# A change to a kernel

A Trainium2 kernel in raw Bass. Each change is traced through the code before it is run; then its result is given, and at the end why.

## The inputs

From the reference program:

~~~python
D_MODEL = 1024
BATCH = 1
SEQ = 256
DEPTH = 1
DEC_BATCH = 1
DEC_SEQ = 512
PAST_LEN = 128
DIFF_HEADS = 4
DIFF_HEAD_DIM = 64
DIFF_WIDTH = DIFF_HEADS * 2 * DIFF_HEAD_DIM
NA_HEADS = 8
NA_HEAD_DIM = 64
NA_WIDTH = NA_HEADS * NA_HEAD_DIM
GRID_W = 64
NA_WIN_ROWS = 8
NA_WIN_COLS = 16
NA_QCB = NA_WIN_COLS
NA_KCB = 2 * NA_WIN_COLS
NA_NCB = GRID_W // NA_QCB
GATE_WIDTH = 2 * D_MODEL
IN_SPLITS = [DIFF_WIDTH, 2 * DIFF_WIDTH, 3 * DIFF_WIDTH, 3 * DIFF_WIDTH + NA_WIDTH, 3 * DIFF_WIDTH + 2 * NA_WIDTH, 3 * DIFF_WIDTH + 3 * NA_WIDTH]
IN_WIDTH = 3 * DIFF_WIDTH + 3 * NA_WIDTH + GATE_WIDTH
T5_BUCKETS = 32
T5_MAX_DIST = 128
Q_BLOCK = 128
N_EXPERTS = 16
EXPERT_FF = 2816
CAPACITY_FACTOR = 2
EPS = 1e-6
kernel_name = "hybrid_diffattn_natten_ec_encoder"
_drawn_inputs = setup_inputs
def setup_inputs(seed: int = 0) -> dict:
    key = jax.random.key(seed)
    ks = jax.random.split(key, 24)
    f32 = jnp.float32
    def nrm(k, shape, scale):
        return scale * jax.random.normal(k, shape, f32)
    def gain(k, shape):
        return 1.0 + 0.02 * jax.random.normal(k, shape, f32)
    return {
        "x_prompt": nrm(ks[0], (BATCH, SEQ, D_MODEL), 1.0),
        "x_sample": nrm(ks[1], (DEC_BATCH, DEC_SEQ, D_MODEL), 1.0),
        "norm1_g": gain(ks[2], (DEPTH, D_MODEL)),
        "w_in": nrm(ks[3], (DEPTH, D_MODEL, IN_WIDTH), D_MODEL ** -0.5),
        "diff_q_norm": gain(ks[4], (DEPTH, DIFF_HEAD_DIM)),
        "diff_k_norm": gain(ks[5], (DEPTH, DIFF_HEAD_DIM)),
        "lambda_q1": nrm(ks[6], (DEPTH, DIFF_HEAD_DIM), 0.1),
        "lambda_k1": nrm(ks[7], (DEPTH, DIFF_HEAD_DIM), 0.1),
        "lambda_q2": nrm(ks[8], (DEPTH, DIFF_HEAD_DIM), 0.1),
        "lambda_k2": nrm(ks[9], (DEPTH, DIFF_HEAD_DIM), 0.1),
        "diff_subln_g": gain(ks[10], (DEPTH, 2 * DIFF_HEAD_DIM)),
        "rel_bias": nrm(ks[11], (T5_BUCKETS, DIFF_HEADS), 0.2),
        "na_q_norm": gain(ks[12], (DEPTH, NA_HEAD_DIM)),
        "na_k_norm": gain(ks[13], (DEPTH, NA_HEAD_DIM)),
        "na_rpb": nrm(ks[14], (DEPTH, NA_HEADS, 2 * NA_WIN_ROWS - 1, 2 * NA_WIN_COLS - 1), 0.2),
        "w_branch_diff": nrm(ks[15], (DEPTH, DIFF_WIDTH, D_MODEL), DIFF_WIDTH ** -0.5),
        "w_branch_na": nrm(ks[16], (DEPTH, NA_WIDTH, D_MODEL), NA_WIDTH ** -0.5),
        "w_out": nrm(ks[17], (DEPTH, D_MODEL, D_MODEL), D_MODEL ** -0.5),
        "norm2_g": gain(ks[18], (DEPTH, D_MODEL)),
        "w_router": nrm(ks[19], (DEPTH, D_MODEL, N_EXPERTS), D_MODEL ** -0.5),
        "w_expert_gate": nrm(ks[20], (DEPTH, N_EXPERTS, D_MODEL, EXPERT_FF), D_MODEL ** -0.5),
        "w_expert_up": nrm(ks[21], (DEPTH, N_EXPERTS, D_MODEL, EXPERT_FF), D_MODEL ** -0.5),
        "w_expert_down": nrm(ks[22], (DEPTH, N_EXPERTS, EXPERT_FF, D_MODEL), EXPERT_FF ** -0.5),
    }
def setup_inputs(seed=0):
    import zlib
    import numpy as np
    out = dict(_drawn_inputs(seed))
    spreads = {}
    factors = {'norm1_g': 2.838,
     'diff_q_norm': 4.521,
     'diff_k_norm': 3.909,
     'lambda_q1': 3.732,
     'lambda_k2': 8.0,
     'diff_subln_g': 4.205,
     'na_q_norm': 8.0,
     'na_k_norm': 8.0,
     'na_rpb': 2.69,
     'norm2_g': 3.677}
    for name, (base, spread) in spreads.items():
        noise = np.random.default_rng([zlib.crc32(name.encode()), seed]).standard_normal(out[name].shape)
        drawn = base * np.exp(spread * noise) if base else spread * noise
        out[name] = __import__('jax').numpy.asarray(drawn.astype(out[name].dtype))
    for name, factor in factors.items():
        out[name] = (out[name] * factor).astype(out[name].dtype)
    return out
~~~

## The kernel

This version passes the check below. Parts that the changes do not touch are left out, as marked.

~~~python
import math
from contextlib import ExitStack
import concourse.bass as bass
from concourse import mybir
P = 128
D = 1024
SP_, SS = 256, 512
N = SP_ + SS
NT = N // P
KD = D // P
HW = 512
FF = 2816
E = 16
HF = FF // 2
QF = FF // 4
QC = QF // 2
FT = HF // P
CP, CS = 2 * SP_ // E, 2 * SS // E
CAP = CP + CS
EPS = 1e-6
LAM0 = 0.8 - 0.6 * math.exp(0.0)
BW = 896
NA_ROWS = 15
GROUPS = [(0, 2), (2, 4)]
# ... lines 25 to 28 left out
ALU = mybir.AluOpType
ACT = mybir.ActivationFunctionType
AX = mybir.AxisListType
C_ID, C_MASK, C_TOK, C_SLOT, C_POW = 0, 128, 192, 198, 262
C_W = C_POW + 64
UNIT = 4 * 512
CHUNKS = []
for _stage, _kinds in (("pd", ("q", "k", "v")), ("pn", ("q", "k", "v")),
                       ("g", ("gate_d0", "br_d0", "gate_d1", "br_d1", "gate_n0", "br_n0", "gate_n1", "br_n1")),
                       ("o", ("out0", "out1"))):
    for _kind in _kinds:
        _at = CHUNKS[-1][2] + CHUNKS[-1][3] if CHUNKS else 0
        CHUNKS.append((_stage, _kind, _at, 1 if _kind[:2] == "br" else 2))
UNITS = CHUNKS[-1][2] + CHUNKS[-1][3]
START_EARLY = 5
XU = []
for _q in range(4):
    XU += [("gate", _q, 0), ("gate", _q, 1)]
    if _q == 2:
        XU += [("down", 0, _c) for _c in range(4)]
    XU += [("up", _q, 0), ("up", _q, 1)]
XU += [("down", 1, _c) for _c in range(4)]
NXU = len(XU)
XUNIT = 3 * D
DT = [(0, 2), (2, 3), (5, 3), (8, 3)]
HR = [(0, 5), (5, 3), (8, 3)]
RAWS, SPLITS = 4, 3
def after(kind, part, c=1):
    return XU.index((kind, part, c))
MISC = {after("gate", 1): [("hidden", 0)], after("gate", 2, 0): [("hidden", 1)], after("gate", 2): [("hidden", 2)],
        after("gate", 3, 0): [("hidden", 3)], after("up", 3): [("tokens", 0)],
        after("down", 1, 0): [("hidden", 4)], after("down", 1, 1): [("hidden", 5), ("tokens", 1)]}
for _j, _w in enumerate([_w for _w in range(2, NXU) if _w not in MISC][:12]):
    MISC[_w] = [("scatter", _j)]
USES = [(w, m) for w in sorted(MISC) for m in MISC[w]]
NU = len(USES)
PRE = 2
NH_ = sum(m[0] != "scatter" for _, m in USES)
def use_no(kind, i):
    return [m for _, m in USES].index((kind, i))
def encoder(nc, x_prompt, x_sample, norm1_g, w_in, diff_q_norm, diff_k_norm, lambda_q1, lambda_k1, lambda_q2,
            lambda_k2, diff_subln_g, rel_bias, na_q_norm, na_k_norm, na_rpb, w_branch_diff, w_branch_na, w_out,
            norm2_g, w_router, w_expert_gate, w_expert_up, w_expert_down, consts, t5_onehot, y_prompt, y_sample):
    ctx = ExitStack()
    with ctx:
        BASE = -(-nc.sbuf_base // 64) * 64
        def at(name, off, cols, parts=P, dt=F32):
            return nc.alloc_sbuf_tensor_at(name, [parts, cols], dt, offset=BASE + 4 * off)[:, :]
        def sem(name):
            return ctx.enter_context(nc.semaphore(name))
# ... lines 79 to 89 left out
        hTh = at("hT_high", 7104, 6144, dt=F32R).rearrange("p (k n) -> p k n", k=KD)
        hTl = at("hT_low", 13248, 6144, dt=F32R).rearrange("p (k n) -> p k n", k=KD)
# ... lines 92 to 95 left out
        kT = [at(f"kT{r}", off, 3072).rearrange("p (c n) -> p c n", c=4) for r, off in enumerate((34752, 49280))]
# ... lines 97 to 105 left out
        t5b = at("t5b", 44992, 1024, 4)
        t5t = at("t5t", 47808, 4, 32)
        napad = at("napad", 47872, 128, 120)
        t5h = at("t5h", 48000, 1024, 32)
        lamv = at("lamv", 49024, 256).rearrange("p (v d) -> p v d", v=4)
# ... lines 111 to 119 left out
        G = at("G", 27072, 4 * E * 64, dt=BF16).rearrange("p (b e s) -> p b e s", b=4, e=E)
        rk = at("rk", 29120, 96).rearrange("p (t e) -> p t e", t=NT)
        R = at("R", 29216, 192).rearrange("p (t e c) -> p t e c", t=NT, c=2)
# ... lines 123 to 155 left out
        gains = small[:, 120:128]
# ... lines 157 to 161 left out
        PS = ctx.enter_context(nc.psum_tensor("PS", [P, 8, 512], F32))
        t5_dram = nc.dram_tensor("t5_dram", [4, 1024], F32, kind="Internal").ap()
        na_dram = nc.dram_tensor("na_dram", [120, 128], F32, kind="Internal").ap()
        t5_rep = nc.dram_tensor("t5_rep", [4, P, 1024], F32, kind="Internal").ap()
        na_rep = nc.dram_tensor("na_rep", [8, 64, NA_ROWS * 128], F32, kind="Internal").ap()
        t_dram = nc.dram_tensor("t_dram", [N, D], F32, kind="Internal").ap()
        s_x = [sem(f"x_loaded{t}") for t in range(NT)]
        s_cst = sem("constants_loaded")
        s_lamv = sem("lambdas_loaded")
        s_tab = sem("tables_loaded")
        s_nz = sem("na_pad_zeroed")
        s_kz = sem("keys_zeroed")
        s_nt = sem("na_table_in_pad")
        s_tm = sem("t5_rows_ready")
        s_tc = sem("t5_rows_in_sbuf")
# ... lines 177 to 187 left out
        w_split = sem("unit_split_ready")
        w_prod = sem("unit_tile_products")
        x_loaded = [sem(f"x_unit_loaded{b}") for b in range(RAWS)]
        x_high = sem("x_unit_high_ready")
# ... lines 192 to 194 left out
        def S(stage, name):
            k = f"{stage}_{name}"
            if k not in sems:
                sems[k] = sem(k)
            return sems[k]
        chain_count = [0]
        def xsrc(a, b, t):
            return a[t * P:(t + 1) * P, :] if t < 2 else b[(t - 2) * P:(t - 1) * P, :]
        def items(heads):
            return [(h, qt, t0, nt) for h in range(heads) for (t0, nt) in GROUPS for qt in range(nt)]
        ATT = {"diff": items(4), "na": items(8)}
        HPI = NT
        def stage_done(eng, k):
            eng.wait_ge(s_pha, k)
            eng.wait_ge(s_phd, k)
        def product_done(eng, chunk, t):
            eng.wait_ge(w_prod, NT * (chunk[2] + chunk[3] - 1) + t + 1)
        OUT = UNITS - 4
        def out_done(eng, t, c):
            eng.wait_ge(w_prod, NT * OUT + 4 * t + 2 * c + 2)
        def split_slot(n):
            return (wh_o[:, n - OUT - 2], wl_o[:, n - OUT - 2]) if n >= OUT + 2 else (wh[:, n % 2], wl[:, n % 2])
        def unit_width(w):
            return DT[XU[w][2]][1] * D if XU[w][0] == "down" else 4 * QF
        block = ctx.enter_context(nc.Block())
        @block.sync
        def _(sp):
            for t in range(NT):
                sp.dma_start(xv[:, t, :], xsrc(x_prompt, x_sample, t)).then_inc(s_x[t], 16)
            def src_of(stage, kind, u):
                if kind[:2] == "br":
                    src, c0 = {"d": w_branch_diff, "n": w_branch_na}[kind[3]], 512 * int(kind[4])
                elif stage == "o":
                    src, c0 = w_out, 512 * int(kind[3])
                elif stage == "g":
                    src, c0 = w_in, 6 * HW + {"d": 0, "n": D}[kind[5]] + 512 * int(kind[6])
                else:
                    src, c0 = w_in, HW * ({"pd": 0, "pn": 3}[stage] + "qkv".index(kind))
                return src[u * 512:(u + 1) * 512, c0:c0 + 512].rearrange("(k p) c -> p k c", p=P)
            for stage, kind, u0, nu in CHUNKS:
                for u in range(u0, u0 + nu):
                    if u >= 2:
                        sp.wait_ge(w_split, u - 1)
                    sp.dma_start(wraw[:, u % 2], src_of(stage, kind, u - u0)).then_inc(w_loaded[u % 2], 16)
                if kind == "out0":
                    sp.wait_ge(S("g", "yn_t"), NT)
                    for t in range(NT):
                        sp.dma_start(xv[:, t, :], xsrc(x_prompt, x_sample, t)).then_inc(s_x[t], 16)
            gate_src = w_expert_gate.rearrange("e (k p) f -> e p k f", p=P)
            up_src = w_expert_up.rearrange("e (k p) f -> e p k f", p=P)
            down_src = w_expert_down.rearrange("e (f p) d -> e p f d", p=P)
            stage_done(sp, 6)
            sp.wait_ge(S("o", "m_t"), 2 * NT)
            with sp.Fori(0, E) as e:
                for w, (kind, q, c) in enumerate(XU):
                    sp.wait_ge(x_split, e * NXU + w + 1)
                    b = w % RAWS
                    if kind == "down":
                        f0, nf = DT[c]
                        src = down_src[e, :, q * FT + f0:q * FT + f0 + nf, :]
                        dst = xraw[:, b, 0:nf * D].rearrange("p (f d) -> p f d", f=nf)
                    else:
                        src = (gate_src if kind == "gate" else up_src)[e, :, 4 * c:4 * c + 4, q * QF:(q + 1) * QF]
                        dst = xraw[:, b, 0:4 * QF].rearrange("p (k f) -> p k f", k=4)
                    sp.dma_start(dst, src).then_inc(x_loaded[b], 16)
            for t in range(NT):
                sp.wait_ge(S("x", "last_added"), 2 * t + 2)
                sp.dma_start(xsrc(y_prompt, y_sample, t), xv[:, t, :]).then_inc(S("x", "stored"), 16)
            sp.wait_ge(S("x", "stored"), 16 * NT)
        @block.gpsimd
        def _(pool):
# ... lines 266 to 269 left out
            def rsqrt(out, in_, w, wait, val, done):
                pool.wait_ge(wait, val)
                nc.gpsimd.tensor_tensor(out, in_, mhalf[:, 0:w], ALU.pow).then_inc(done, 1)
# ... lines 273 to 275 left out
            pool.dma_start(na_dram, napad).then_inc(s_scr, 16)
            pool.wait_ge(s_tc, 1)
            pool.dma_start(t5_dram, t5b).then_inc(s_scr, 16)
            pool.wait_ge(s_scr, 32)
            t5_src = bass.AP(t5_dram.tensor, 0, [[1024, 4], [0, P], [1, 1024]])
# ... lines 281 to 301 left out
            def mask_bias(nh):
                b = nh % 2
                pool.wait_ge(s_b[b], 32 * (nh // 2 - 2) + 64)
                v = bias[:, b, :].rearrange("p (j k) -> p j k", j=14)
                nc.gpsimd.tensor_tensor(v, v, mask.unsqueeze(1).to_broadcast((P, 14, 64)), ALU.add).then_inc(s_bm, 1)
            def norm_rs(stage, jobs, w):
                for j in range(jobs):
                    rsqrt(rs[:, j % 4, 0:w], ss[:, j % 4, 0:w], w, S(stage, "ss"), j + 1, S(stage, "rs"))
# ... lines 310 to 323 left out
            pool.wait_ge(S("o", "m_t"), 2 * NT)
            pool.dma_start(g2b, norm2_g.to_broadcast((P, D))).then_inc(S("rt", "g2"), 16)
            for t in range(NT):
                rsqrt(nrs[:, t:t + 1], nss[:, t:t + 1], 1, S("n2", "ss"), t + 1, S("n2", "rs"))
                pool.wait_ge(S("n2", "hn"), t + 1)
                pool.dma_start(t_dram[t * P:(t + 1) * P, :], tn[:, t % 2, :]).then_inc(S("n2", f"stored{t % 2}"), 16)
            nc.gpsimd.iota(iota_tok, pattern=[[1, N]], base=0, channel_multiplier=0,
                           allow_small_or_imprecise_dtypes=True).then_inc(S("x", "iota"), 1)
            pool.wait_ge(S("n2", "stored0"), 48)
            pool.wait_ge(S("n2", "stored1"), 48)
            pool.wait_ge(S("rt", "tables"), 1)
            for e in range(E + 1):
                if e == 1:
                    pool.wait_ge(S("x", "misc"), PRE)
                elif e > 1:
                    pool.wait_ge(S("x", "misc"), PRE + NU * (e - 2) + use_no("tokens", 1) + 1)
                col = min(e, E - 1) + 1
                pool.indirect_dma_start(xe, None, t_dram, bass.IndirectOffsetOnAxis(ap=idxi[:, col:col + 1], axis=0)
                                        ).then_inc(S("x", "xe"), 16)
            pool.wait_ge(S("x", "xe"), 16 * (E + 1))
        @block.tensor
        def _(pe):
            mm = nc.tensor.matmul
            pe.sem_inc(x_used, SPLITS)
            pe.wait_ge(s_cst, 32)
            pe.wait_ge(s_tab, 32)
            for b in range(2):
                i = mm(PS[0:4, 6 + b, :], t5t, t5h[:, b * 512:(b + 1) * 512], start=True, stop=True)
            i.then_inc(s_tm, 1)
            def split_product(out, sh, sl, mh, ml, first, last):
                mm(out, sh, mh, start=first, stop=False)
                mm(out, sh, ml, start=False, stop=False)
                return mm(out, sl, mh, start=False, stop=last)
            for t in range(NT):
                pe.wait_ge(S("n1", "hn"), t + 1)
                for q in range(2):
                    j = 2 * t + q
                    if j >= 4:
                        pe.wait_ge(S("n1", "tev"), j - 3)
                    for k in range(4):
                        i = nc.tensor.transpose(PS[:, j % 4, k * P:(k + 1) * P],
                                                hn[:, t % 2, (4 * q + k) * P:(4 * q + k + 1) * P], ident)
                    i.then_inc(S("n1", "tr"), 1)
            def transposes(stage, jt, src, done):
                if jt >= 2:
                    pe.wait_ge(S(stage, "tev"), jt - 1)
                for c in range(4):
                    i = nc.tensor.transpose(PS[:, 6 + jt % 2, c * P:(c + 1) * P], src[:, c * P:(c + 1) * P], ident)
                i.then_inc(S(stage, done), 1)
            def chunk_steps(chunks):
                return [(c, u, t) for c in range(len(chunks)) for u in range(chunks[c][3]) for t in range(NT)]
            def chunk_product(chunks, c, u, t, sh, sl, bank_free):
                stage, kind, u0, nu = chunks[c]
                n = u0 + u
                if t == 0:
                    pe.wait_ge(w_split, n + 1)
                if u == 0:
                    bank_free(c, t)
                for k in range(4):
                    i = split_product(PS[:, t, :], sh[:, 4 * u + k, t * P:(t + 1) * P],
                                      sl[:, 4 * u + k, t * P:(t + 1) * P], wh[:, n % 2, k], wl[:, n % 2, k],
                                      u == 0 and k == 0, u == nu - 1 and k == 3)
                i.then_inc(w_prod, 1)
            def after_attention(br, t):
                pe.wait_ge(S(br, "biased" if t < 4 else "aT"), len(ATT[br]))
            def project(stage, before):
                chunks = [c for c in CHUNKS if c[0] == stage]
                steps = chunk_steps(chunks)
                if before is None:
                    stage_done(pe, 1)
                def bank_free(c, t):
                    if c > 0:
                        pe.wait_ge(S(stage, "pused"), NT * (c - 1) + t + 1)
                    elif before is not None:
                        after_attention(before, t)
                done_at, jt = [], 0
                for n, (c, u, t) in enumerate(steps):
                    if before is None or n >= START_EARLY:
                        chunk_product(chunks, c, u, t, hTh, hTl, bank_free)
                    if u == 1 and c < 2:
                        done_at.append(n)
                    while jt < len(done_at) and n >= done_at[jt] + 2:
                        if jt == 0 and before is not None:
                            pe.wait_ge(S(before, "out"), len(ATT[before]))
                        pe.wait_ge(S(stage, "qn"), jt + 1)
                        transposes(stage, jt, qn[:, jt % 2, :], "tr")
                        jt += 1
            def attend(br, stage, following):
                pe.wait_ge(S(stage, "tev"), 2 * NT)
                pe.wait_ge(S(stage, "pused"), 2 * NT + 4)
                chunks = [c for c in CHUNKS if c[0] == following]
                L = ATT[br]
# ... lines 416 to 453 left out
            project("pd", None)
            pe.wait_ge(s_kz, 2)
            attend("diff", "pd", "pn")
            project("pn", "diff")
            attend("na", "pn", "g")
            chunks = [c for c in CHUNKS if c[0] == "g"]
            def g_bank_free(c, t):
                if c > 0:
                    kind = chunks[c - 1][1]
                    pe.wait_ge(S("g", "sig" if kind[:4] == "gate" else "mul"), NT * ((c - 1) // 2) + t + 1)
                else:
                    after_attention("na", t)
            def transpose_merged(j):
                t, q = j % NT, j // NT
                if j == 0:
                    pe.wait_ge(S("g", "tev"), 2 * NT)
                    pe.wait_ge(S("g", "mul"), 3 * NT)
                elif j >= NT:
                    pe.wait_ge(S("g", "mul"), 3 * NT + t + 1)
                if j >= 2:
                    pe.wait_ge(S("o", "tev"), j - 1)
                for k in range(4):
                    i = nc.tensor.transpose(PS[:, 6 + j % 2, k * P:(k + 1) * P],
                                            mm_[:, t, (4 * q + k) * P:(4 * q + k + 1) * P], ident)
                i.then_inc(S("o", "m_t"), 1)
            for n, (c, u, t) in enumerate(chunk_steps(chunks)):
# ... lines 480 to 489 left out
                if kind[:2] == "br" and u == 0 and t == 0:
                    pe.wait_ge(S("g", "tev"), NT if kind[3] == "d" else 2 * NT)
                sh, sl = (yTh, yTl) if kind[:2] == "br" else (hTh, hTl)
                if n >= START_EARLY:
# ... lines 494 to 497 left out
            pe.wait_ge(S("g", "mul"), 3 * NT + 4)
            def out_product(t, c):
                if t >= 2:
                    pe.wait_ge(S("o", "added"), 2 * (t - 2) + c + 1)
                for u in range(2):
                    n = OUT + 2 * c + u
                    if t == 0:
                        pe.wait_ge(w_split, n + 1)
                    if c == 0:
                        pe.wait_ge(S("o", "tev"), u * NT + t + 1)
                    uh, ul = split_slot(n)
                    for k in range(4):
                        i = split_product(PS[:, 2 * (t % 2) + c, :], hTh[:, 4 * u + k, t * P:(t + 1) * P],
                                          hTl[:, 4 * u + k, t * P:(t + 1) * P], uh[:, k], ul[:, k],
                                          u == 0 and k == 0, u == 1 and k == 3)
                    i.then_inc(w_prod, 1)
            def transpose_normed(t):
                pe.wait_ge(S("n2", "hn"), t + 1)
                for q in range(2):
                    j = 2 * t + q
                    if j >= 2:
                        pe.wait_ge(S("n2", "tev"), j - 1)
                    for k in range(4):
                        i = nc.tensor.transpose(PS[:, 4 + q, k * P:(k + 1) * P],
                                                tn[:, t % 2, (4 * q + k) * P:(4 * q + k + 1) * P], ident)
                    i.then_inc(S("n2", "tr"), 1)
            def router_logits(t):
                pe.wait_ge(S("n2", "tev"), 2 * t + 2)
                for k in range(KD):
                    i = mm(PS[:, 6, t * E:(t + 1) * E], tT[:, t % 2, k, :], wrt_v[:, k, :],
                           start=k == 0, stop=k == KD - 1)
                i.then_inc(S("rt", "logits"), 1)
            pe.wait_ge(S("rt", "wrt"), 16)
            for t in range(NT + 2):
                if t < NT:
                    out_product(t, 0)
                if t >= 2:
                    router_logits(t - 2)
                if t < NT:
                    out_product(t, 1)
                if 1 <= t <= NT:
                    transpose_normed(t - 1)
            pe.wait_ge(S("rt", "aff"), 1)
            for t in range(NT):
                i = nc.tensor.transpose(PS[0:E, t // 4, (t % 4) * P:(t % 4 + 1) * P], aff[:, t, :], ident)
            i.then_inc(S("rt", "affT"), 1)
            pe.wait_ge(S("rt", "rank"), 1)
            for t in range(NT):
                i = nc.tensor.transpose(PS[:, 7, t * E:(t + 1) * E], cumT[:, t * P:(t + 1) * P], ident[0:E, 0:E])
            i.then_inc(S("rt", "rkT"), 1)
            for t in range(NT):
                if t == 0:
# ... lines 550 to 555 left out
                for e in range(E):
                    i = mm(PS[p0:p0 + w, 3 if smp else 2, 6 * e:6 * e + 6], G[:, t % 4, e, 0:w],
                           R3[:, t, e].rearrange("p m c -> p (m c)"),
                           start=(t == first and e == 0), stop=t == last, skip_group_check=True)
                i.then_inc(S("rt", "slots"), 1)
            def transpose_tokens(q):
                for k in range(4):
                    i = nc.tensor.transpose(PS[:, 6 + q % 2, k * CAP:(k + 1) * CAP],
                                            xe[:, (4 * q + k) * P:(4 * q + k + 1) * P], ident[0:CAP, 0:CAP])
                i.then_inc(S("x", "misc"), 1)
            def scatter(j, bank):
                t, half = divmod(j, 2)
                lhs = scat[:, t * P:(t + 1) * P]
                cols = slice(half * 512, (half + 1) * 512)
                mm(PS[:, bank, :], lhs, yeh[:, cols], start=True, stop=False)
                mm(PS[:, bank, :], lhs, yel[:, cols], start=False, stop=True).then_inc(S("x", "misc"), 1)
            stage_done(pe, 7)
            pe.wait_ge(S("x", "xe"), 16)
# ... lines 574 to 633 left out
        def _(act):
            a_ = nc.scalar.activation
            unit = [0]
            def split_units(upto):
                while unit[0] < min(upto, UNITS):
                    n = unit[0]
                    act.wait_ge(w_loaded[n % 2], 16 * (n // 2 + 1))
                    if n >= OUT + 2:
                        act.wait_ge(s_phd, 6)
                    elif n >= 2:
                        act.wait_ge(w_prod, NT * (n - 1))
                    a_(split_slot(n)[0], wraw[:, n % 2], ACT.Copy).then_inc(w_high, 1)
                    unit[0] += 1
            for dst, src, done in ((cst, consts, s_cst), (g1b, norm1_g.to_broadcast((P, D)), s_cst),
                                   (t5h, t5_onehot, s_tab), (t5t, rel_bias, s_tab)):
                act.dma_start(dst, src).then_inc(done, 16)
            for i, lv in enumerate((lambda_q1, lambda_k1, lambda_q2, lambda_k2)):
                act.dma_start(lamv[:, i, :], lv.to_broadcast((P, 64))).then_inc(s_lamv, 16)
            for col, g, w in ((0, diff_q_norm, 64), (1, diff_k_norm, 64), (2, diff_subln_g, 128), (3, na_q_norm, 64),
                              (4, na_k_norm, 64)):
                for r in range(P // w):
                    act.dma_start(gains[r * w:(r + 1) * w, col:col + 1],
                                  g.rearrange("a d -> d a")).then_inc(s_lamv, 16)
            for t in range(NT):
                act.wait_ge(s_x[t], 16)
                if t > 0:
                    act.wait_ge(S("n1", "sq"), t)
                a_(junk, xv[:, t, :], ACT.Square, accum_out=nss[:, t:t + 1]).then_inc(S("n1", "sq"), 1)
            act.wait_ge(s_tm, 1)
            a_(t5b, PS[0:4, 6:8, :].rearrange("p b n -> p (b n)"), ACT.Copy).then_inc(s_tc, 1)
            for t in range(NT):
                for q in range(2):
                    j = 2 * t + q
                    act.wait_ge(S("n1", "tr"), j + 1)
                    a_(hTh[:, 4 * q:4 * q + 4, t * P:(t + 1) * P],
                       PS[:, j % 4, :].rearrange("p (k n) -> p k n", k=4), ACT.Copy).then_inc(S("n1", "high"), 1)
            split_units(2)
            act.wait_ge(S("n1", "high"), 2 * NT)
            act.sem_inc(s_pha, 1)
            act.wait_ge(s_lam, 1)
            a_(lam[:, 2:4], lam[:, 0:2], ACT.Exp).then_inc(s_lae, 1)
            def square(stage, j, src):
                if j >= 2:
                    act.wait_ge(S(stage, "ss"), j - 1)
                a_(sq[:, j % 2, :], src, ACT.Square).then_inc(S(stage, "sq"), 1)
            def evac_t(stage, jt, g0):
                c, t = divmod(jt, NT)
                act.wait_ge(S(stage, "tr"), jt + 1)
                src = PS[:, 6 + jt % 2, :].rearrange("p (c n) -> p c n", c=4)
                gain = gains[:, g0 + c:g0 + c + 1]
                if c == 0:
                    i = a_(qT[:, :, t * P:(t + 1) * P], src, ACT.Copy, scale=gain)
                else:
                    for r in range(2):
                        rows = slice(64 * r, 64 * r + 64)
                        i = a_(kT[r][rows, :, t * P:(t + 1) * P], src[rows], ACT.Copy, scale=gain[rows])
                i.then_inc(S(stage, "tev"), 1)
            def project(stage, g0):
                chunks = [c for c in CHUNKS if c[0] == stage]
                jt = 0
                for c, (_, kind, u0, nu) in enumerate(chunks):
                    split_units(u0 + nu + 1)
                    for t in range(NT):
                        j = NT * c + t
                        if c < 2:
                            product_done(act, chunks[c], t)
                            square(stage, j, PS[:, t, :])
                        if jt <= j - 2 and jt < 2 * NT:
                            evac_t(stage, jt, g0)
                            jt += 1
                    while c == 1 and jt < 2 * NT:
                        evac_t(stage, jt, g0)
                        jt += 1
                    split_units(u0 + nu + 2)
                act.wait_ge(S(stage, "tev"), 2 * NT)
                act.sem_inc(s_pha, 1)
            def attend(br):
                L = ATT[br]
                nm = 2 if br == "diff" else 1
                for step in range(len(L) + 3):
# ... lines 714 to 723 left out
                    if br == "diff" and 0 <= a < len(L):
                        n = L[a][3] * P
                        act.wait_ge(S(br, "ratio"), a + 1)
                        v = sT[:, a % 4, 1, 0:n]
                        a_(v, v, ACT.Copy, scale=ri[:, a % 8, 1:2]).then_inc(S(br, "second"), 1)
                    a = step - 3
                    if a >= 0:
                        n = L[a][3] * P
                        act.wait_ge(S(br, "tr"), a + 1)
                        if a >= 2:
                            act.wait_ge(S(br, "pv"), a - 1)
                        a_(aT[:, a % 2, 0:n], PS[:, 4 + a % 2, 0:n], ACT.Copy).then_inc(S(br, "aT"), 1)
                act.wait_ge(S(br, "aT"), len(L))
                act.sem_inc(s_pha, 1)
# ... lines 738 to 744 left out
            attend("na")
            def high_t(stage, jt, dst, signal, val, gain=None):
                act.wait_ge(signal, val)
                src = PS[:, 6 + jt % 2, :].rearrange("p (c n) -> p c n", c=4)
                i = a_(dst, src, ACT.Copy) if gain is None else a_(dst, src, ACT.Copy, scale=gain)
                i.then_inc(S(stage, "high"), 1)
            def merged_high(j):
                t, q = j % NT, j // NT
                high_t("o", j, hTh[:, 4 * q:4 * q + 4, t * P:(t + 1) * P], S("o", "m_t"), j + 1)
            chunks = [c for c in CHUNKS if c[0] == "g"]
            for c, (_, kind, u0, nu) in enumerate(chunks):
                split_units(u0 + nu + 1)
                if kind[:4] == "gate":
                    half = int(kind[6])
                    for t in range(NT):
# ... lines 760 to 769 left out
                        dst = mm_[:, t, half * 512:(half + 1) * 512] if kind[5] == "d" else sg_n[:, t, :]
                        a_(dst, PS[:, t, :], ACT.Sigmoid).then_inc(S("g", "sig"), 1)
                if kind == "br_n1":
                    for j in range(NT, NT + 4):
# ... lines 774 to 781 left out
            for t in range(NT + 1):
                if t < NT:
                    act.wait_ge(S("o", "added"), 2 * t + 2)
                    if t >= 2:
                        act.wait_ge(S("n2", "tr"), 2 * (t - 1))
                        act.wait_ge(S("n2", f"stored{t % 2}"), 16 * (t // 2))
                    a_(tn[:, t % 2, :], xv[:, t, :], ACT.Square, accum_out=nss[:, t:t + 1]).then_inc(S("n2", "sq"), 1)
                if t > 0:
                    for q in range(2):
# ... lines 791 to 794 left out
                        a_(tT[:, (t - 1) % 2, 4 * q:4 * q + 4, :], PS[:, 4 + q, :].rearrange("p (k n) -> p k n", k=4),
                           ACT.Copy).then_inc(S("n2", "tev"), 1)
            def unit_high(e, w):
                act.wait_ge(x_loaded[w % RAWS], e * 16 * (NXU // RAWS) + 16 * (w // RAWS + 1))
                act.wait_ge(x_used, e * NXU + w + 1)
                n = unit_width(w)
                a_(xh[:, w % SPLITS, 0:n], xraw[:, w % RAWS, 0:n], ACT.Copy).then_inc(x_high, 1)
            unit_high(0, 0)
            act.wait_ge(S("rt", "shift"), 1)
# ... lines 804 to 812 left out
            def misc_high(what, j, n, bank):
                act.wait_ge(S("x", "misc"), n)
                c0, w = (j * 4 * CAP, 4 * CAP) if what == "tokens" else (HR[j % 3][0] * CAP, HR[j % 3][1] * CAP)
                dst = xTh if what == "tokens" else hidh
                a_(dst[:, c0:c0 + w], PS[:, bank, 0:w], ACT.Copy).then_inc(S("x", "misc_high"), 1)
            for q in range(PRE):
                misc_high("tokens", q, q + 1, 6 + q)
# ... lines 820 to 843 left out
            with act.Fori(0, E - 1) as e:
                expert_body(e, False)
            expert_body(E - 1, True)
            act.wait_ge(S("x", "cur"), E + 1)
            act.wait_ge(x_used, NXU * E + SPLITS)
            for half in range(2):
                i = a_(yeh[:, half * 512:(half + 1) * 512], PS[0:CAP, 4 + half, :], ACT.Copy, scale=cur_g)
            i.then_inc(S("x", "ye_high"), 1)
        @block.vector
        def _(dve):
            v = nc.vector
            def link(ins):
                chain_count[0] += 1
                ins.then_inc(s_dv, 1)
                dve.wait_ge(s_dv, chain_count[0])
            unit = [0]
            def low(out, src, high):
                return v.tensor_tensor(out, src, high.bitcast(F32), ALU.subtract)
            def split_units(upto):
                while unit[0] < min(upto, UNITS):
                    n = unit[0]
                    dve.wait_ge(w_high, n + 1)
                    high, lows = split_slot(n)
                    low(lows, wraw[:, n % 2], high).then_inc(w_split, 1)
                    unit[0] += 1
            dve.sem_inc(x_split, RAWS - 1)
            for r in range(2):
                v.memset(kT[r][64 * (1 - r):64 * (2 - r)], 0.0).then_inc(s_kz, 1)
            dve.wait_ge(s_cst, 32)
            def mean_eps(out, in_, w, done):
                return v.tensor_scalar(out, in_, 1.0 / w, EPS, ALU.mult, ALU.add).then_inc(done, 1)
            def norm_tokens(stage, gb, dst, bufs_free, then):
                for t in range(NT + 2):
                    if t < NT:
                        dve.wait_ge(S(stage, "sq"), t + 1)
                        mean_eps(nss[:, t:t + 1], nss[:, t:t + 1], D, S(stage, "ss"))
                    if 0 < t <= NT:
                        u = t - 1
                        dve.wait_ge(S(stage, "rs"), u + 1)
                        bufs_free(u)
                        v.scalar_tensor_tensor(dst[:, u % 2, :], xv[:, u, :], nrs[:, u:u + 1], gb, ALU.mult,
                                               ALU.mult).then_inc(S(stage, "hn"), 1)
                    if t > 1:
                        then(t - 2)
            def hn_free(u):
                if u >= 2:
                    dve.wait_ge(S("n1", "tr"), 2 * (u - 1))
            def hT_low(t):
                for q in range(2):
                    j = 2 * t + q
                    dve.wait_ge(S("n1", "high"), j + 1)
                    dst = (slice(None), slice(4 * q, 4 * q + 4), slice(t * P, (t + 1) * P))
                    low(hTl[dst], PS[:, j % 4, :].rearrange("p (k n) -> p k n", k=4), hTh[dst]
                        ).then_inc(S("n1", "tev"), 1)
            norm_tokens("n1", g1b, hn, hn_free, hT_low)
            split_units(2)
            dve.wait_ge(S("n1", "tev"), 2 * NT)
            dve.sem_inc(s_phd, 1)
            dve.wait_ge(s_lamv, 16 * 13)
            for m in range(2):
                i = v.tensor_tensor(lamv[:, 2 * m, :], lamv[:, 2 * m, :], lamv[:, 2 * m + 1, :], ALU.mult)
            link(i)
            for m in range(2):
                i = v.tensor_reduce(lam[:, m:m + 1], lamv[:, 2 * m, :], AX.X, ALU.add)
            i.then_inc(s_lam, 1)
            dve.wait_ge(s_lam, 1)
            for c, s_ in ((0, 0.125), (2, 1.0 - LAM0), (3, 0.125)):
                i = v.tensor_scalar(gains[:, c:c + 1], gains[:, c:c + 1], s_, None, ALU.mult)
            dve.wait_ge(s_lae, 1)
            link(v.scalar_tensor_tensor(lam[:, 0:1], lam[:, 2:3], LAM0, lam[:, 3:4], ALU.add, ALU.subtract))
            def reduce_sq(stage, j, heads, hd):
                dve.wait_ge(S(stage, "sq"), j + 1)
                if j >= 4:
                    dve.wait_ge(S(stage, "qn"), j - 3)
                link(v.tensor_reduce(ss[:, j % 4, 0:heads], sq[:, j % 2, :].rearrange("p (h d) -> p h d", h=heads),
                                     AX.X, ALU.add))
                mean_eps(ss[:, j % 4, 0:heads], ss[:, j % 4, 0:heads], hd, S(stage, "ss"))
            def scale_q(stage, j, dst, src, heads, hd):
                dve.wait_ge(S(stage, "rs"), j + 1)
                r = rs[:, j % 4, 0:heads].unsqueeze(2).to_broadcast((P, heads, hd))
                return v.tensor_tensor(dst.rearrange("p (h d) -> p h d", h=heads),
                                       src.rearrange("p (h d) -> p h d", h=heads), r, ALU.mult
                                       ).then_inc(S(stage, "qn"), 1)
            def scale_proj(stage, j):
                if j >= 2:
                    dve.wait_ge(S(stage, "tr"), j - 1)
                scale_q(stage, j, qn[:, j % 2, :], PS[:, j % NT, :], 8, 64)
                dve.wait_ge(S(stage, "qn"), j + 1)
                dve.sem_inc(S(stage, "pused"), 1)
            def project(stage):
                chunks = [c for c in CHUNKS if c[0] == stage]
                for c, (_, kind, u0, nu) in enumerate(chunks):
                    split_units(u0 + nu + 1)
                    for t in range(NT):
                        j = NT * c + t
                        if c < 2:
                            reduce_sq(stage, j, 8, 64)
                            if t > 0:
                                scale_proj(stage, j - 1)
                        else:
                            product_done(dve, chunks[c], t)
                            v.tensor_copy(vv[:, t, :], PS[:, t, :]).then_inc(S(stage, "pused"), 1)
                    if c < 2:
                        scale_proj(stage, NT * c + NT - 1)
                    split_units(u0 + nu + 2)
                dve.wait_ge(S(stage, "pused"), 3 * NT)
                dve.sem_inc(s_phd, 1)
            def attend(br):
                L = ATT[br]
# ... lines 953 to 1014 left out
            attend("na")
            def low_t(stage, jt, dl, dh, gain=None):
                dve.wait_ge(S(stage, "high"), jt + 1)
                src = PS[:, 6 + jt % 2, :].rearrange("p (c n) -> p c n", c=4)
                if gain is None:
                    i = low(dl, src, dh)
                else:
                    dl2, dh2 = dl, dh.bitcast(F32)
                    i = v.scalar_tensor_tensor(dl2, src, gain, dh2, ALU.mult, ALU.subtract)
                i.then_inc(S(stage, "tev"), 1)
            def merged_low(j):
                t, q = j % NT, j // NT
                dst = (slice(None), slice(4 * q, 4 * q + 4), slice(t * P, (t + 1) * P))
                low_t("o", j, hTl[dst], hTh[dst])
# ... lines 1029 to 1074 left out
            def unit_low(e, w):
                n = unit_width(w)
                dve.wait_ge(x_high, e * NXU + w + 1)
                low(xl[:, w % SPLITS, 0:n], xraw[:, w % RAWS, 0:n], xh[:, w % SPLITS, 0:n]).then_inc(x_split, 1)
            dve.wait_ge(S("rt", "logits"), NT)
            lg = PS[:, 6, 0:NT * E].rearrange("p (t e) -> p t e", t=NT)
            v.tensor_copy(aff, lg)
            v.tensor_reduce(rmx, lg, AX.X, ALU.max, negate=True).then_inc(S("rt", "shift"), 1)
            unit_low(0, 0)
            dve.wait_ge(S("rt", "exp"), 1)
            link(v.reciprocal(rrs, rsm))
            v.tensor_tensor(aff, aff, rrs.unsqueeze(2).to_broadcast((P, NT, E)), ALU.mult).then_inc(S("rt", "aff"), 1)
            dve.wait_ge(S("rt", "aff"), 1)
            v.tensor_copy(R[:, :, :, 1], aff)
# ... lines 1089 to 1135 left out
            def misc_low(what, j, n, n_high, bank):
                dve.wait_ge(S("x", "misc_high"), n_high)
                c0, w = (j * 4 * CAP, 4 * CAP) if what == "tokens" else (HR[j % 3][0] * CAP, HR[j % 3][1] * CAP)
                dh, dl = (xTh, xTl) if what == "tokens" else (hidh, hidl)
                low(dl[:, c0:c0 + w], PS[:, bank, 0:w], dh[:, c0:c0 + w]).then_inc(S("x", "misc_read"), 1)
            def slot_tables(e, val):
                v.tensor_copy(cur_f, idxf[:, bass.ds(e, 1)])
                v.tensor_copy(cur_g, gate_s[:, bass.ds(e, 1)]).then_inc(S("x", "cur"), 1)
                dve.wait_ge(S("x", "cur"), val)
                v.tensor_scalar(scat, iota_tok, cur_f, None, ALU.is_equal).then_inc(S("x", "onehot"), 1)
            def result_low(val):
                dve.wait_ge(S("x", "ye_high"), val)
                for half in range(2):
                    cols = slice(half * 512, (half + 1) * 512)
                    i = v.scalar_tensor_tensor(yel[:, cols], PS[0:CAP, 4 + half, :], cur_g,
                                               yeh[:, cols].bitcast(F32), ALU.mult, ALU.subtract)
                i.then_inc(S("x", "ye_low"), 1)
# ... lines 1153 to 1197 left out
_INS = ["x_prompt", "x_sample", "norm1_g", "w_in", "diff_q_norm", "diff_k_norm", "lambda_q1", "lambda_k1",
# ... lines 1199 to 1206 left out
    col = np.arange(P) % 64
# ... lines 1208 to 1220 left out
def kernel(**inputs):
# ... lines 1222 to 1226 left out
    def give(name, a):
        arrays[name] = a
        args.append(nc.dram_tensor(name, a.shape, mybir.dt.from_np(a.dtype), kind="ExternalInput").ap())
# ... lines 1230 to 1235 left out
    args.append(nc.dram_tensor("out_prompt", (SP_, D), F32, kind="ExternalOutput").ap())
    args.append(nc.dram_tensor("out_sample", (SS, D), F32, kind="ExternalOutput").ap())
# ... lines 1238 to 1242 left out
~~~

## The check

Each version is built for the chip and then run in the instruction-level simulator with its race detector on. The run must end, and the outputs must be finite and agree with the reference within bounds. A version can fail by a data race, a semaphore race, a deadlock, NaN or inf, wrong values, a read of memory that it has not written, or a refusal by the build. The simulator fills memory that was never written with NaN and refuses most reads of bytes that still belong to an earlier tile.

## Change 1, to the kernel above

~~~diff
--- before.py
+++ after.py
@@ -40,6 +40,7 @@
         _at = CHUNKS[-1][2] + CHUNKS[-1][3] if CHUNKS else 0
         CHUNKS.append((_stage, _kind, _at, 1 if _kind[:2] == "br" else 2))
 UNITS = CHUNKS[-1][2] + CHUNKS[-1][3]
+OUT_ORDER = [(0, 0), (1, 0), (0, 1), (1, 1)] + [(_t, _c) for _t in range(2, NT) for _c in range(2)]
 START_EARLY = 5
 XU = []
 for _q in range(4):
@@ -211,7 +212,7 @@
             eng.wait_ge(w_prod, NT * (chunk[2] + chunk[3] - 1) + t + 1)
         OUT = UNITS - 4
         def out_done(eng, t, c):
-            eng.wait_ge(w_prod, NT * OUT + 4 * t + 2 * c + 2)
+            eng.wait_ge(w_prod, NT * OUT + 2 * OUT_ORDER.index((t, c)) + 2)
         def split_slot(n):
             return (wh_o[:, n - OUT - 2], wl_o[:, n - OUT - 2]) if n >= OUT + 2 else (wh[:, n % 2], wl[:, n % 2])
         def unit_width(w):
@@ -236,6 +237,14 @@
                     if u >= 2:
                         sp.wait_ge(w_split, u - 1)
                     sp.dma_start(wraw[:, u % 2], src_of(stage, kind, u - u0)).then_inc(w_loaded[u % 2], 16)
+                if u0 == 0:
+                    for i, lv in enumerate((lambda_q1, lambda_k1, lambda_q2, lambda_k2)):
+                        sp.dma_start(lamv[:, i, :], lv.to_broadcast((P, 64))).then_inc(s_lamv, 16)
+                    for col, g, w in ((0, diff_q_norm, 64), (1, diff_k_norm, 64), (2, diff_subln_g, 128), (3, na_q_norm, 64),
+                                      (4, na_k_norm, 64)):
+                        for r in range(P // w):
+                            sp.dma_start(gains[r * w:(r + 1) * w, col:col + 1],
+                                          g.rearrange("a d -> d a")).then_inc(s_lamv, 16)
                 if kind == "out0":
                     sp.wait_ge(S("g", "yn_t"), NT)
                     for t in range(NT):
@@ -361,7 +370,7 @@
                     if j >= 4:
                         pe.wait_ge(S("n1", "tev"), j - 3)
                     for k in range(4):
-                        i = nc.tensor.transpose(PS[:, j % 4, k * P:(k + 1) * P],
+                        i = nc.tensor.transpose(PS[:, 4 + j % 4, k * P:(k + 1) * P],
                                                 hn[:, t % 2, (4 * q + k) * P:(4 * q + k + 1) * P], ident)
                     i.then_inc(S("n1", "tr"), 1)
             def transposes(stage, jt, src, done):
@@ -389,13 +398,13 @@
             def project(stage, before):
                 chunks = [c for c in CHUNKS if c[0] == stage]
                 steps = chunk_steps(chunks)
-                if before is None:
-                    stage_done(pe, 1)
                 def bank_free(c, t):
                     if c > 0:
                         pe.wait_ge(S(stage, "pused"), NT * (c - 1) + t + 1)
                     elif before is not None:
                         after_attention(before, t)
+                    else:
+                        pe.wait_ge(S("n1", "tev"), 2 * (t + 1) if t < 4 else 2 * NT)
                 done_at, jt = [], 0
                 for n, (c, u, t) in enumerate(steps):
                     if before is None or n >= START_EARLY:
@@ -529,12 +538,12 @@
                 i.then_inc(S("rt", "logits"), 1)
             pe.wait_ge(S("rt", "wrt"), 16)
             for t in range(NT + 2):
-                if t < NT:
-                    out_product(t, 0)
-                if t >= 2:
+                for i, (tile, c) in enumerate(OUT_ORDER[2 * t:2 * t + 2]):
+                    if i == 1 and t >= 2:
+                        router_logits(t - 2)
+                    out_product(tile, c)
+                if t >= NT:
                     router_logits(t - 2)
-                if t < NT:
-                    out_product(t, 1)
                 if 1 <= t <= NT:
                     transpose_normed(t - 1)
             pe.wait_ge(S("rt", "aff"), 1)
@@ -647,13 +656,6 @@
             for dst, src, done in ((cst, consts, s_cst), (g1b, norm1_g.to_broadcast((P, D)), s_cst),
                                    (t5h, t5_onehot, s_tab), (t5t, rel_bias, s_tab)):
                 act.dma_start(dst, src).then_inc(done, 16)
-            for i, lv in enumerate((lambda_q1, lambda_k1, lambda_q2, lambda_k2)):
-                act.dma_start(lamv[:, i, :], lv.to_broadcast((P, 64))).then_inc(s_lamv, 16)
-            for col, g, w in ((0, diff_q_norm, 64), (1, diff_k_norm, 64), (2, diff_subln_g, 128), (3, na_q_norm, 64),
-                              (4, na_k_norm, 64)):
-                for r in range(P // w):
-                    act.dma_start(gains[r * w:(r + 1) * w, col:col + 1],
-                                  g.rearrange("a d -> d a")).then_inc(s_lamv, 16)
             for t in range(NT):
                 act.wait_ge(s_x[t], 16)
                 if t > 0:
@@ -666,8 +668,9 @@
                     j = 2 * t + q
                     act.wait_ge(S("n1", "tr"), j + 1)
                     a_(hTh[:, 4 * q:4 * q + 4, t * P:(t + 1) * P],
-                       PS[:, j % 4, :].rearrange("p (k n) -> p k n", k=4), ACT.Copy).then_inc(S("n1", "high"), 1)
-            split_units(2)
+                       PS[:, 4 + j % 4, :].rearrange("p (k n) -> p k n", k=4), ACT.Copy).then_inc(S("n1", "high"), 1)
+                if t % 2 == 1:
+                    split_units(t // 2 + 1)
             act.wait_ge(S("n1", "high"), 2 * NT)
             act.sem_inc(s_pha, 1)
             act.wait_ge(s_lam, 1)
@@ -867,8 +870,6 @@
                     low(lows, wraw[:, n % 2], high).then_inc(w_split, 1)
                     unit[0] += 1
             dve.sem_inc(x_split, RAWS - 1)
-            for r in range(2):
-                v.memset(kT[r][64 * (1 - r):64 * (2 - r)], 0.0).then_inc(s_kz, 1)
             dve.wait_ge(s_cst, 32)
             def mean_eps(out, in_, w, done):
                 return v.tensor_scalar(out, in_, 1.0 / w, EPS, ALU.mult, ALU.add).then_inc(done, 1)
@@ -893,10 +894,11 @@
                     j = 2 * t + q
                     dve.wait_ge(S("n1", "high"), j + 1)
                     dst = (slice(None), slice(4 * q, 4 * q + 4), slice(t * P, (t + 1) * P))
-                    low(hTl[dst], PS[:, j % 4, :].rearrange("p (k n) -> p k n", k=4), hTh[dst]
+                    low(hTl[dst], PS[:, 4 + j % 4, :].rearrange("p (k n) -> p k n", k=4), hTh[dst]
                         ).then_inc(S("n1", "tev"), 1)
+                if t % 2 == 1:
+                    split_units(t // 2 + 1)
             norm_tokens("n1", g1b, hn, hn_free, hT_low)
-            split_units(2)
             dve.wait_ge(S("n1", "tev"), 2 * NT)
             dve.sem_inc(s_phd, 1)
             dve.wait_ge(s_lamv, 16 * 13)
@@ -911,6 +913,8 @@
                 i = v.tensor_scalar(gains[:, c:c + 1], gains[:, c:c + 1], s_, None, ALU.mult)
             dve.wait_ge(s_lae, 1)
             link(v.scalar_tensor_tensor(lam[:, 0:1], lam[:, 2:3], LAM0, lam[:, 3:4], ALU.add, ALU.subtract))
+            for r in range(2):
+                v.memset(kT[r][64 * (1 - r):64 * (2 - r)], 0.0).then_inc(s_kz, 1)
             def reduce_sq(stage, j, heads, hd):
                 dve.wait_ge(S(stage, "sq"), j + 1)
                 if j >= 4:
~~~

### Trace

1. The diff, hunk by hunk.
 - Module level: new list `OUT_ORDER`, 4 + 2*4 = 12 pairs.
 - `out_done`: the `w_prod` threshold now comes from the index in `OUT_ORDER`.
 - SP: thirteen small DMAs (`lamv`, `gains`, `s_lamv`) are issued after chunk 0's two unit loads.
 - PE n1 transposes: bank `j % 4` becomes `4 + j % 4`, that is banks 4 to 7.
 - PE `project`: `stage_done(pe, 1)` is removed and a per-tile wait on n1 `tev` is added.
 - PE out loop: products follow `OUT_ORDER`, and `router_logits` is placed differently.
 - ACT: the thirteen DMAs are gone; n1 evacuation reads banks 4 to 7; `split_units(t // 2 + 1)` runs at odd t.
 - DVE: `hT_low` has the same bank shift and the same early splits; the `kT` memsets (`s_kz`) move to after the lambda link.

2. `s_lamv` count. The `lamv` loop gives 4. The gains loop gives 2+2+1+2+2 = 9. The total is 13, and DVE waits `16 * 13`. `u0 == 0` holds only for the first chunk, so the DMAs are issued once. DVE still waits for the full sum before reading `lamv` or scaling `gains`. SP reaches these DMAs without any wait, because units 0 and 1 have none. The count agrees.

3. Do the early splits deadlock? At t=1 the call is `split_units(1)` (unit 0), at t=3 `split_units(2)` (unit 1), and at t=5 `split_units(3)`, which is one unit more than before. For unit 2, ACT waits `w_loaded[0] >= 32` and `w_prod >= 6`.
 SP loads unit 2 after `w_split >= 1`, which unit 0 satisfies. PE must finish unit 0's six products. They need `w_split >= 1` and `tev` 2, 4, 6, 8, 12, 12. `tev` 12 needs n1 `high` 12, which ACT issued before this `split_units(3)`, and DVE's `hT_low(5)` increments `tev` before its own split. PE has issued all its transposes by then. So w_prod reaches 6, ACT goes on, and DVE follows on `w_high >= 3`. No cycle forms.

4. Does removing `stage_done(pe, 1)` expose `hTh`/`hTl`? Product tile t reads columns of tile t, both halves. Those are complete at `tev >= 2(t+1)`, since DVE increments after both the high part (waited through n1 `high`) and the low part. For t=4 and 5 the wait is 12. That also frees banks 4 and 5 for products, because the last n1 reads of those banks (j=8, 9) are counted. Banks 0 to 3 are no longer used by n1. The projection's own transposes into banks 6 and 7 come after the tile 4 product, so after `tev` 12. The removed wait is covered as far as the printed lines show.

5. n1 transposes among themselves. j=4 reuses bank 4 and waits `tev >= 1`, which counts j=0's low read; that read follows ACT's high read. j=11 waits `tev >= 8`, covering j=7. The ring is sound for its own contents.

6. Who else holds banks 4 to 7 at that time? PE first issues `mm(PS[0:4, 6 + b, :], t5t, ...)` for b=0 and 1, filling banks 6 and 7 on partitions 0 to 3, and then `i.then_inc(s_tm, 1)`. The reader is ACT: `act.wait_ge(s_tm, 1)` then `a_(t5b, PS[0:4, 6:8, :]...)`, with `s_tc` as its completion. The transposes j=2 (bank 6) and j=3 (bank 7) now write all 128 partitions of those banks. Is there a wait between the read and these writes?
 For t=1, PE waits `S("n1", "hn") >= 2`. The guard `if j >= 4` skips j=2 and j=3. PE's printed stream from its start to this loop has no wait on `s_tc`; only Pool waits on it, before storing `t5b`.

7. Could `hn >= 2` imply that the ACT copy is done? ACT's order is six squares (t=0 to 5), then the `s_tm` wait, then the `t5b` copy, then the n1 evacuations.
 DVE's `norm_tokens` produces hn 2 in its trip t=2. That trip waits `sq >= 3`, then `rs >= 2`; `hn_free(1)` has no wait. Before it, trip 0 needs `sq` 1, and trip 1 needs `sq` 2 and `rs` 1. `then(0)`, which waits on n1 `high`, comes after the hn 2 instruction in trip 2.
 So hn 2 depends on squares 0 to 2 and not on the copy, which sits behind squares 3, 4 and 5, each needing its own `s_x[t]` load. Nothing orders PE's writes at j=2 and j=3 after ACT's read.

8. Could Pool's unseen early lines supply the order through `rs`? Pool waits `s_tc` before its `t5_dram` store, and the n1 rsqrt calls are in left-out lines. If they came after the `pool.wait_ge(s_tc, 1)`, rs would follow the copy.
 The waits around this can be tested. With Pool waiting `s_tc` first, ACT's squares need only `s_x` and earlier `sq`, so this would not deadlock. The left-out lines 273 to 275 stand right after the `rsqrt` definition and before the wait on `s_tc`; lines 281 to 301 follow it. Three lines fit a loop of six n1 rsqrt calls plus the wait for the pad before `pool.dma_start(na_dram, napad)`. The rsqrt helper defined immediately above also suits that place, but the text is not printed. The printed PE, ACT and DVE lines give no order.

9. What happens if it is unordered. PE's write and ACT's read of the same bytes in banks 6 and 7 race. On hardware, the Trainium skill's PSUM page says two engines on one bank and quadrant at once raise a collision. If the transposes land before the copy, the T5 table becomes transposed activations, so values would be wrong too. The detector's race comes first.

10. `OUT_ORDER`. `w_prod` offsets are (0,0) 2, (1,0) 4, (0,1) 6, (1,1) 8, (2,0) 10, and (5,1) 24. Each product increments twice, so the thresholds match. Product (1,0) uses bank 2 and waits o `tev` NT+2. `w_split` for units OUT and OUT+1 was waited at (0,0), and for the other two at (0,1). Product (2,0) waits `added >= 1`. Slices for t=6 and 7 are empty, and `if t >= NT` issues logits 4 and 5; trips 2 to 5 issue logits 0 to 3 between their two products. `transpose_normed(0)` runs in trip 1 after (0,1). All six logits are issued once.

11. `kT` memsets. PE waits `s_kz` 2 before `attend`. The zeroed halves (rows 64(1-r) onward in `kT[r]`) are disjoint from the rows `evac_t` writes. The later time does not hurt readers.

12. Weighing. The splits, counts and reorder hold. The fault met first is the early one: banks 6 and 7 are overwritten by n1 transposes j=2 and j=3 with no wait for ACT's `t5b` copy. The only escape would be Pool's unseen rsqrt loop standing behind `s_tc`, which its placement makes unlikely. The forecast is a data race in PSUM, with wrong bias values as its consequence.

Verdict before the run: it fails with a data race (chance of passing: 9 in 100).

### Result

The version failed with a data race.

~~~text
PsumBankConflict: PSUM bank conflict (core 0): Activation READ(PS) and the earlier PE WRITE(PS) both use PSUM bank 6, partitions 0-31, and nothing orders them: the earlier instruction is PE instruction #14 and engine Activation is only synchronized with PE instructions through #2.
Prior Instruction I-625 :  PE Matmult out=[dt.float32@PS_set+3456:[[4096, 128], [1, 128]]] in=[dt.float32@cst_49_set:[[326, 128], [1, 128]], dt.float32@hn_74_set+1408:[[2048, 128], [1, 128]]] start_tensor_calc=True stop_tensor_calc=True is_transpose=True tile_size=(128, 128) tile_position=(0, 0)  update:S[n1_tr]++1
Current Instruction I-5084 : ACT Activation wait:S[t5_rows_ready]>=1 out=[dt.float32@t5b_77_set:[[1024, 4], [1, 1024]]] in=[dt.float32@PS_set+3072:[[4096, 4], [1, 1024]], 0, 1, 0] func=ActivationFunctionType.Copy  update:S[t5_rows_in_sbuf]++1
~~~

## Trying a fix

Steps 6 and 7 found it. PE instruction #14 (I-625) is the bank-6 transpose j=2, which the guard `if j >= 4` skips. I-5084 is ACT's `t5b` read, synchronized with PE only through #2. PE must wait on `s_tc` before j=2 and j=3.

~~~diff
--- before.py
+++ after.py
@@ -366,4 +366,6 @@
             for t in range(NT):
                 pe.wait_ge(S("n1", "hn"), t + 1)
+                if t == 1:
+                    pe.wait_ge(s_tc, 1)
                 for q in range(2):
                     j = 2 * t + q
~~~

The wait puts all later writes to banks 6 and 7 after ACT's copy. No cycle forms: the copy needs `s_tm`, issued earlier by PE, and six squares that depend only on `s_x` and earlier squares. Banks 4 and 5 stay free for t=0. The remaining risk is the early unit splits: they may write buffers whose left-out placement overlaps something still read, which the first fault could have hidden. Chance of passing: 84 in 100.

The patched version passed the check.

The check confirms the wait on `s_tc`; nothing was run on a chip. The patch cures the fault: transposes j=2 and j=3 now follow the copy's read. It gives up their overlap with ACT's squares 3 to 5 and the copy, while the early splits and the moved banks stay. Another way is to move the T5 rows instead, to banks 0 and 1 for product and copy, with an `s_tc` wait before the first projection product (not run).

## Why change 1 failed

The rule is that of the Trainium skill's PSUM page: two engines on one bank and quadrant need ordering, whoever reads or writes. Before the change n1 used banks 0 to 3, and `stage_done(pe, 1)`, whose ACT half is signalled after the copy, stood before the next write to banks 6 and 7. A chip is exposed too: a collision, or a `t5b` filled with transposed activations (not run).

The trace in hindsight. The forecast of a data race was right. Steps 6 and 7 decided it and hold: banks 6 and 7 for j=2 and j=3, the skipped guard, and `hn` 2 not depending on the copy. Step 8 rested on left-out Pool lines and guessed their place; the message settles it, since it finds no order between the transpose and ACT's copy by any path. The patched version keeps the reordered out products, the early splits and the moved `kT` memsets, and it passed the check with them.

To carry over. When a transpose ring moves to other PSUM banks, list every earlier tenant of the new banks and find what orders the ring's first writes, which its own guard skips, after that tenant's last access, read or write.
